# A change to a kernel

A Trainium2 kernel in raw Bass. Each change is traced through the code before it is run; then its result is given, and at the end why.

## The inputs

From the reference program:

~~~python
D_MODEL = 1024
BATCH = 1
SEQ = 1024
DEPTH = 1
PLE_DIM = 256
EPS = 1e-6
N_HEADS = 8
QK_NOPE = 64
QK_ROPE = 32
QK_HEAD = QK_NOPE + QK_ROPE
V_HEAD = 64
Q_LORA = 256
KV_LORA = 128
ROPE_THETA = 10000.0
Q_BLOCK = 128
ATTN_WIDTH = N_HEADS * V_HEAD
POOL_WINDOWS = (2, 4, 8, 16)
POOL_GROUPS = 4
POOL_WIDTH = 512
POOL_GROUP_DIM = POOL_WIDTH // POOL_GROUPS
N_EXPERTS = 32
TOP_K = 4
D_EXPERT = 1024
SWIGLU_ALPHA = 1.702
SWIGLU_LIMIT = 7.0
EXPERT_BLOCK = 128
IN_SPLITS = (Q_LORA, Q_LORA + KV_LORA, Q_LORA + KV_LORA + QK_ROPE,
             Q_LORA + KV_LORA + QK_ROPE + POOL_WIDTH)
IN_PROJ_WIDTH = Q_LORA + KV_LORA + QK_ROPE + POOL_WIDTH + 2 * D_MODEL
kernel_name = "hybrid_mla_pool_moe_ple_block"
~~~

The reference program's inputs, by name, type and shape:

~~~text
x: float32 [1, 1024, 1024]
p: float32 [1, 1, 1024, 256]
positions: int32 [1, 1024]
g_mix: float32 [1, 1024]
w_in: float32 [1, 1024, 2976]
g_q_lat: float32 [1, 256]
w_q_b: float32 [1, 256, 768]
g_kv_lat: float32 [1, 128]
w_kv_b: float32 [1, 128, 1024]
g_q_head: float32 [1, 96]
g_k_nope: float32 [1, 64]
g_k_rope: float32 [1, 32]
w_pool: float32 [1, 4, 128, 128]
pool_scale: float32 [1, 512]
w_attn_out: float32 [1, 512, 1024]
w_pool_out: float32 [1, 512, 1024]
w_o: float32 [1, 1024, 1024]
g_ffn: float32 [1, 1024]
w_router: float32 [1, 1024, 32]
b_router: float32 [1, 32]
w_gate_up: float32 [1, 32, 1024, 2048]
b_gate_up: float32 [1, 32, 2048]
w_down: float32 [1, 32, 1024, 1024]
b_down: float32 [1, 32, 1024]
g_ple: float32 [1, 1024]
w_ple_gate: float32 [1, 1024, 1024]
w_ple: float32 [1, 256, 1024]
~~~

## The kernel

This version passes the check below. Parts that the changes do not touch are left out, as marked.

~~~python
from contextlib import ExitStack
import numpy as np
import concourse.bass as bass
from concourse import mybir
ALU = mybir.AluOpType
ACT = mybir.ActivationFunctionType
AX = mybir.AxisListType
F32 = mybir.dt.float32
BF16 = mybir.dt.bfloat16
I32 = mybir.dt.int32
U32 = mybir.dt.uint32
P = 128
# ... lines 13 to 16 left out
TOP_K = 4
POOL_WINDOWS = (2, 4, 8, 16)
NEG = -1e30
BANK = 512
WIDTHS = (160, 156, 152, 148, 144, 140, 136, 132, 128)
WIDTH = WIDTHS[0]
# ... lines 23 to 37 left out
def nothing(n, b):
    pass
def pair_loop(eng, tiles, body, first=0):
# ... lines 41 to 43 left out
def view(arena, start, *dims):
    flat = arena[:, start:start + int(np.prod(dims))]
    if len(dims) == 1:
        return flat
    names = "abc"[:len(dims)]
    return flat.rearrange(
        f"p ({' '.join(names)}) -> p {' '.join(names)}", **{n: d for n, d in zip(names, dims)})
def build(nc, x, p, positions, g_mix, w_in, g_q_lat, w_q_b, g_kv_lat, w_kv_b, g_q_head, g_k_nope,
          g_k_rope, w_pool, pool_scale, w_attn_out, w_pool_out, w_o, g_ffn, w_router, b_router,
          w_gate_up, b_gate_up, w_down, b_down, g_ple, w_ple_gate, w_ple, out):
    S, D = x.shape[1:]
    T = S // P
    K = D // P
# ... lines 57 to 67 left out
    E = w_router.shape[2]
    FF = w_down.shape[2]
    KF = FF // P
# ... lines 71 to 76 left out
    ROWS = S * TOP_K
# ... lines 78 to 84 left out
    y_dram = nc.dram_tensor("expert_rows", [S * TOP_K + WIDTH, D], F32).ap()
    item_dram = nc.dram_tensor("items", [ITEM_ROWS, ITEM_FIELDS], I32).ap()
    with ExitStack() as top:
        def sb(name, shape, dt=F32, ctx=top):
            return ctx.enter_context(nc.sbuf_tensor(name, shape, dt))
# ... lines 90 to 92 left out
        arena_a = sb("arena_a", [P, 8192])
# ... lines 94 to 105 left out
        def wait_value(eng, sem, value):
            if not isinstance(value, int):
                value = eng.to_reg(value)
                eng.wait_ge(always, 1)
            eng.wait_ge(sem, value)
# ... lines 111 to 129 left out
            def sem(n):
                if n not in sems:
                    sems[n] = ctx.enter_context(nc.semaphore(f"{name}_{n}"))
                return sems[n]
# ... lines 134 to 136 left out
        def front():
            ctx, sem = stage("front")
            PAD = POOL_WINDOWS[-1]
            with ctx:
# ... lines 141 to 190 left out
                with nc.Block() as block:
                    @block.sync
                    def _(sp):
                        sp.dma_start(xt[0], x2d[0:P, :]).then_inc(sem("x0"), 16)
                        sp.dma_start(gain_row[:, :], g_mix[0].partition_broadcast(P)).then_inc(sem("gain"), 16)
# ... lines 196 to 213 left out
                    def _(pool):
# ... lines 215 to 227 left out
                        pool.dma_start(g_qh, g_q_head[0].partition_broadcast(P)).then_inc(sem("g_small"), 16)
                        pool.dma_start(g_kn, g_k_nope[0].partition_broadcast(P)).then_inc(sem("g_small"), 16)
                        pool.dma_start(g_kr, g_k_rope[0].partition_broadcast(P)).then_inc(sem("g_small"), 16)
# ... lines 231 to 241 left out
                        pool.sem_inc(sem("rotated"), 2)
# ... lines 243 to 493 left out
                    def _(dve):
# ... lines 495 to 500 left out
                        def angles():
# ... lines 502 to 519 left out
                            for part in (c1, c2, c3):
                                dve.wait_ge(sem("v"), v)
                                dve.scalar_tensor_tensor(ang, turns, -part, ang, ALU.mult, ALU.add).then_inc(sem("v"), 1)
                                dve.scalar_tensor_tensor(ang_c, turns_c, -part, ang_c, ALU.mult, ALU.add).then_inc(sem("v"), 1)
# ... lines 524 to 575 left out
                        def windows(n):
# ... lines 577 to 583 left out
                            for j in range(G):
                                into, lo = sums[j % 2], 2 * shift - 1
# ... lines 586 to 591 left out
                            for g, window in enumerate(POOL_WINDOWS):
                                first = PAD + (window if n == 0 else 0)
# ... lines 594 to 626 left out
        def attend():
            ctx, sem = stage("att")
            with ctx:
# ... lines 630 to 646 left out
                with nc.Block() as block:
# ... lines 648 to 652 left out
                    def _(pool):
# ... lines 654 to 665 left out
                        pool.sem_inc(sem("fetched"), 1)
# ... lines 667 to 682 left out
                    def _(pe):
# ... lines 684 to 691 left out
                        def scores(h, b, s):
# ... lines 693 to 696 left out
                            width = (s + 1) * P
# ... lines 698 to 754 left out
                    def _(act):
                        def keep_q(h, b):
                            for j, (src, dst, half) in enumerate(fills(h, b)):
                                wait_value(act, sem("qk_psum"), 4 * h + (j + 1))
                                act.activation(dst[0:HD, half * BANK:(half + 1) * BANK], turn[half][0:HD, :], ACT.Copy).then_inc(sem("qk_kept"), 1)
# ... lines 760 to 844 left out
        def merge():
            ctx, sem = stage("merge")
            with ctx:
# ... lines 848 to 854 left out
                with nc.Block() as block:
                    @block.sync
                    def _(sp):
# ... lines 858 to 861 left out
                        def load(c, b):
                            s = sem(f"w{b}")
                            sp.dma_start(wga[b], w_in[:, columns(GATE_A, c)].rearrange("(k p) n -> p k n", p=P)).then_inc(s, 16)
                            sp.dma_start(wgp[b], w_in[:, columns(GATE_P, c)].rearrange("(k p) n -> p k n", p=P)).then_inc(s, 16)
                            sp.dma_start(wya[b], w_attn_out[:, columns(0, c)].rearrange("(k p) n -> p k n", p=P)).then_inc(s, 16)
                            sp.dma_start(wyp[b], w_pool_out[:, columns(0, c)].rearrange("(k p) n -> p k n", p=P)).then_inc(s, 16)
# ... lines 868 to 877 left out
                    def _(pe):
# ... lines 879 to 891 left out
                        for n in (0, 1):
                            for j, (src, kk) in enumerate(((attnT, KA), (mixedT, KO))):
                                for k in range(kk):
                                    m = pe.matmul(banks[4 * n + 2 + j][:, :], wy_first[j][:, k, :], src[:, k, n * BANK:(n + 1) * BANK],
                                                  start=(k == 0), stop=(k == kk - 1))
                            m.then_inc(sem("psum_full"), 1)
                        with pe.Fori(0, K // 2 - 1) as i:
# ... lines 899 to 902 left out
                    def _(act):
# ... lines 904 to 909 left out
                        with act.Fori(0, K // 2 - 1) as i:
# ... lines 911 to 914 left out
                    def _(dve):
# ... lines 916 to 927 left out
                        with dve.Fori(0, K // 2 - 1) as i:
# ... lines 929 to 932 left out
                    def _(pool):
                        def column(c, b):
                            for n in (0, 1):
                                wait_value(pool, sem("psum_read"), 2 * c + (n + 1))
                                pool.tensor_tensor(mT[:, bass.ds(c, 1), n * BANK:(n + 1) * BANK].rearrange("p o s -> p (o s)"),
                                                   prod[n][0], prod[n][1], ALU.add).then_inc(sem("merged"), 1)
                        pair_loop(pool, K, column)
        CW = 4 * P
        CT = CW // P
# ... lines 942 to 944 left out
        wd = view(arena_w, 2 * K * FF, KF, D)
        w_gu_here = [top.enter_context(nc.semaphore(f"w_gu{c}")) for c in range(CH)]
        w_dn_here = top.enter_context(nc.semaphore("w_dn"))
        def load_gate_up(eng, e, c):
            for w, at in ((wg, c * CW), (wu, FF + c * CW)):
                eng.dma_start(w[c], w_gate_up[bass.ds(e, 1)][:, :, at:at + CW].rearrange("o (k p) n -> p (o k) n", p=P)).then_inc(w_gu_here[c], 16)
        def load_down(eng, e):
            eng.dma_start(wd, w_down[bass.ds(e, 1)].rearrange("o (k p) n -> p (o k) n", p=P)).then_inc(w_dn_here, 16)
        REST = WIDTH - P
        xg = view(arena_a, 0, D)
        QUARTERS = P // REST
        QW = D // QUARTERS
        xq = view(arena_a, D, QW)
        idx_a = view(arena_m, 11 * WIDTH + 32, 1).bitcast(I32)
        idx_b = view(arena_m, 11 * WIDTH + 33, 1).bitcast(I32)
        idx_q = view(arena_m, 11 * WIDTH + 34, 1).bitcast(I32)
        rows_listed, rows_here, rows_split = (top.enter_context(nc.semaphore(n)) for n in ("rows_listed", "rows_here", "rows_split"))
        h2_quarters = h2_dram.rearrange("s (q w) -> (s q) w", w=QW)
        def gather_rows(pool, slot, i):
            pool.dma_start(idx_a, list_dram[bass.ds(slot, P), :]).then_inc(rows_listed, 16)
            for q in range(QUARTERS):
                pool.dma_start(idx_b[q * REST:(q + 1) * REST, :], list_dram[bass.ds(slot + P, REST), :]).then_inc(rows_listed, 16)
            wait_value(pool, rows_listed, 80 * i)
            pool.tensor_scalar(idx_q, idx_b, float(QUARTERS), quarter[:, :], ALU.mult, ALU.add).then_inc(rows_split, 1)
            pool.indirect_dma_start(xg, None, h2_dram, bass.IndirectOffsetOnAxis(idx_a, 0)).then_inc(rows_here, 16)
            wait_value(pool, rows_split, i)
            pool.indirect_dma_start(xq, None, h2_quarters, bass.IndirectOffsetOnAxis(idx_q, 0)).then_inc(rows_here, 16)
        tok = view(arena_h, 5120, T).bitcast(I32)
        part = view(arena_h, 5130, 1)
        base = view(arena_h, 5536, E)
        start_e = view(arena_h, 6048, E)
        dst = [view(arena_h, 5576 + 4 * b, TOP_K).bitcast(I32) for b in (0, 1)]
        tokb = [view(arena_h, 5584 + b, 1).bitcast(I32) for b in (0, 1)]
        top_all = view(arena_h, 5632, T, 8)
        slot_all, e_all, row_all = (view(arena_a, 7168 + T * TOP_K * j, T, TOP_K) for j in range(3))
        scattered, idx_here = (top.enter_context(nc.semaphore(n)) for n in ("scattered", "idx_here"))
        def route():
            ctx, sem = stage("route")
            with ctx:
                w_out = view(arena_w, 2 * K * FF, K, D)
                xt = [view(arena_a, D * b, D) for b in (0, 1)]
                x1 = [view(arena_a, D * (2 + b), D) for b in (0, 1)]
                h2 = [view(arena_a, D * (4 + b), D) for b in (0, 1)]
                junk = view(arena_a, D * 6, D)
# ... lines 989 to 997 left out
                idxf = view(arena_h, 5200, TOP_K)
                onehot = view(arena_h, 5248, TOP_K, E)
                taken = view(arena_h, 5376, TOP_K, E)
                slot_e = view(arena_h, 5504, E)
                destf = view(arena_h, 5568, TOP_K)
# ... lines 1003 to 1008 left out
                with nc.Block() as block:
                    @block.sync
                    def _(sp):
                        sp.dma_start(gain_row[:, :], g_ffn[0].partition_broadcast(P)).then_inc(sem("gain"), 16)
# ... lines 1013 to 1015 left out
                        sp.dma_start(b_r, b_router[0].partition_broadcast(P)).then_inc(sem("w_r"), 16)
# ... lines 1017 to 1019 left out
                        sp.sem_inc(sem("rows_free"), 2)
                        for n in range(T):
# ... lines 1022 to 1026 left out
                            sp.dma_start(x1_dram[n * P:(n + 1) * P, :], x1[b]).then_inc(sem("stored"), 16)
                            sp.dma_start(h2_dram[n * P:(n + 1) * P, :], h2[b]).then_inc(sem("stored"), 16)
                            sp.wait_ge(sem("stored"), 32 * n + 32)
                            sp.sem_inc(sem("rows_free"), 1)
# ... lines 1031 to 1033 left out
                    def _(pool):
                        pool.memset(zeros, 0).then_inc(sem("zeros"), 1)
                        pool.iota(tok, pattern=[[P, T]], base=0, channel_multiplier=1).then_inc(sem("consts"), 1)
                        pool.iota(part, pattern=[[1, 1]], base=0, channel_multiplier=1,
# ... lines 1038 to 1051 left out
                        def fetch(n, b):
                            if not isinstance(n, int):
                                wait_value(pool, sem("x1_psum"), n - 1)
                            pool.tensor_copy(mts[b], mT[:, :, bass.ds(n * P, P)]).then_inc(sem("fetched"), 1)
                        def scatter(n, b, last=False):
                            pool.tensor_copy(tokb[b], tok[:, bass.ds(n, 1)]).then_inc(sem("tokb"), 1)
                            wait_value(pool, sem("dst"), n + 1)
                            wait_value(pool, sem("tokb"), n + 1)
                            for j in range(TOP_K):
                                pool.indirect_dma_start(list_dram, bass.IndirectOffsetOnAxis(dst[b][:, j:j + 1], 0), tokb[b], None
                                                        ).then_inc(scattered, 16)
                            if not last:
                                wait_value(pool, scattered, 64 * n + 64)
                                pool.sem_inc(sem("dst_free"), 1)
                        pool.sem_inc(sem("dst_free"), 2)
# ... lines 1067 to 1069 left out
                        with pool.Fori(0, T // 2 - 1) as i:
# ... lines 1071 to 1074 left out
                        pool.wait_ge(sem("stored"), 32 * T)
                        pool.wait_ge(idx_here, 2)
                        pool.indirect_dma_start(xg, None, h2_dram, bass.IndirectOffsetOnAxis(idx_a, 0)).then_inc(rows_here, 16)
                        pool.indirect_dma_start(xq, None, h2_quarters, bass.IndirectOffsetOnAxis(idx_q, 0)).then_inc(rows_here, 16)
                    @block.tensor
                    def _(pe):
                        def project(n, b, between):
# ... lines 1082 to 1086 left out
                            for part in range(4):
                                j = part // 2
                                for k in range(part % 2 * K // 2, (part % 2 + 1) * K // 2):
                                    m = pe.matmul(banks[2 * b + j][:, :], tile[:, k, :], w_out[:, k, j * BANK:(j + 1) * BANK],
                                                  start=(k == 0), stop=(k == K - 1))
                                if part == 3:
                                    m.then_inc(sem("x1_psum"), 1)
                                if between and part:
                                    between[part - 1](n - 1, 1 - b)
# ... lines 1096 to 1112 left out
                        with pe.Fori(0, T // 2 - 1) as i:
# ... lines 1114 to 1127 left out
                    def _(act):
# ... lines 1129 to 1137 left out
                        with act.Fori(0, T // 2 - 1) as i:
# ... lines 1139 to 1145 left out
                    def _(dve):
# ... lines 1147 to 1154 left out
                        then(dve.tensor_scalar(start_e, iota_e[:, :], float(S), None, ALU.mult))
# ... lines 1156 to 1158 left out
                        def norm(n, b):
# ... lines 1160 to 1162 left out
                            for j in (0, 1):
                                half = slice(j * BANK, (j + 1) * BANK)
# ... lines 1165 to 1178 left out
                        def choose(n, b, last=False):
# ... lines 1180 to 1189 left out
                            dve.tensor_copy(top_all[:, bass.ds(n, 1), :].rearrange("p o e -> p (o e)"), top8)
                            step(3, dve.tensor_copy(idxf, idx8[:, 0:TOP_K]))
                            step(4, dve.tensor_tensor(onehot, iota_e[:, :].unsqueeze(1).broadcast_to([P, TOP_K, E]),
                                                      idxf.unsqueeze(2).broadcast_to([P, TOP_K, E]), ALU.is_equal))
# ... lines 1194 to 1199 left out
                            step(6, dve.tensor_tensor(taken, onehot, slot_e.unsqueeze(1).broadcast_to([P, TOP_K, E]), ALU.mult))
# ... lines 1201 to 1206 left out
                            dve.tensor_copy(slot_all[:, bass.ds(n, 1), :].rearrange("p o k -> p (o k)"), destf)
                            dve.tensor_copy(e_all[:, bass.ds(n, 1), :].rearrange("p o k -> p (o k)"), idxf)
# ... lines 1209 to 1212 left out
                        with dve.Fori(0, T // 2 - 1) as i:
# ... lines 1214 to 1223 left out
        pT = view(arena_w, 22 * D, KP, S)
        emb = view(arena_a, 0, T, D)
        emb_made, emb_kept = (top.enter_context(nc.semaphore(n)) for n in ("emb_made", "emb_kept"))
        def embed(pe, n, pair):
            for j, bank in enumerate(pair):
                for k in range(KP):
                    m = pe.matmul(bank[:, :], pT[:, k, n * P:(n + 1) * P], w_emb[:, k, j * BANK:(j + 1) * BANK],
                                  start=(k == 0), stop=(k == KP - 1))
            m.then_inc(emb_made, 1)
        def experts():
            ctx, sem = stage("ex")
            with ctx:
                y_a = view(arena_a, 2 * D, D)
                y_b = view(arena_a, 3 * D, 2, P)
                xT = view(arena_a, 4 * D, K, WIDTH)
                actT = view(arena_a, 4 * D + K * WIDTH, KF, WIDTH)
                gc, sg, gs = ([view(arena_m, WIDTH * (2 * j + b), WIDTH) for b in (0, 1)] for j in range(3))
                uc = [view(arena_m, WIDTH * (8 + j), WIDTH) for j in range(3)]
                bias = view(arena_m, 11 * WIDTH, 3 * K)
                expo = view(arena_h, 5696, T, TOP_K)
# ... lines 1244 to 1248 left out
                NW = len(WIDTHS)
                lo = view(arena_h, 6084, 1)
                bounds = view(arena_h, 6128, NW)
                ranked = view(arena_h, 6096, E)
                wider = view(arena_a, 7168 + 3 * P, NW, E)
                key, cls, oh, first, shift_e, nit = (view(arena_a, 7840 + E * j, E) for j in range(6))
                ahead, items_ahead = (view(arena_h, at, E, E) for at in (6144, 7168))
                oh_all = view(arena_h, 6144, T * TOP_K, E)
                fields = view(arena_h, 6016, ITEM_FIELDS)
                fields_i = view(arena_h, 6032, ITEM_FIELDS).bitcast(I32)
                yT = view(arena_m, 12 * WIDTH, K, P)
# ... lines 1260 to 1281 stand in the diff
                        sp.dma_start(items[:, :], item_dram.rearrange("(o i) f -> o (i f)", o=1)).then_inc(sem("table"), 16)
# ... lines 1283 to 1295 stand in the diff
                        pool.tensor_copy(tokb[1], tok[:, T - 1:T]).then_inc(sem("tokb"), 1)
                        pool.wait_ge(sem("tokb"), 1)
                        for j in range(TOP_K):
                            pool.indirect_dma_start(list_dram, bass.IndirectOffsetOnAxis(dst[1][:, j:j + 1], 0), tokb[1], None
                                                    ).then_inc(scattered, 16)
                        pool.wait_ge(scattered, 64 * T)
                        pool.wait_ge(sem("table"), 32)
                        n = n_items(pool)
                        with pool.Fori(0, n) as i:
                            wait_value(pool, sem("x_psum"), 2 * i + 2)
                            gather_rows(pool, field(pool, i + 1, 1, 0, SLOTS - P), i + 1)
                        wait_value(pool, rows_here, 32 * n + 32)
                    @block.tensor
                    def _(pe):
                        def turn_x(i, rest):
                            wait_value(pe, rows_here, 32 * i + 32)
                            if not isinstance(i, int):
                                wait_value(pe, sem("y_kept"), 3 * i)
                            if rest:
                                for h in (0, 1):
                                    pe.transpose(x_rest[:, h * P:(h + 1) * P], xq[:, h * P:(h + 1) * P], ident[:, :])
                            for j, bank in enumerate(x_bank):
                                for h in range(4):
# ... lines 1319 to 1325 stand in the diff
                                during(f, 0)
                                c, at = f // CT, (f % CT) * P
                                if f % CT == 0:
                                    wait_value(pe, w_gu_here[c], 32 * i + 32)
                                if f >= 3:
                                    wait_value(pe, sem("gu_read"), KF * i + (f - 2))
                                for w, to in ((wg, 0), (wu, WIDTH)):
                                    for k in range(K):
# ... lines 1334 to 1340 stand in the diff
                                return pe.matmul(DN[d % 2][:, 0:width], wd[:, k, d * P:(d + 1) * P], actT[:, k, 0:width],
                                                 start=(k == 0), stop=(k == KF - 1), skip_group_check=True)
                            wait_value(pe, w_dn_here, 16 * i + 16)
                            for k in range(KF - 1):
                                wait_value(pe, sem("act"), KF * i + (k + 1))
                                part(0, k)
                            for k in range(KF // 2):
                                part(1, k)
                            wait_value(pe, sem("act"), KF * i + KF)
                            part(0, KF - 1).then_inc(sem("dn_psum"), 1)
                            for k in range(KF // 2, KF):
                                m = part(1, k)
                            m.then_inc(sem("dn_psum"), 1)
                            wait_value(pe, sem("xT_last"), i + 2)
                            turn_y(K * i + 1, 0, width > P)
                            for d in range(2, K):
                                during(d, 1)
                                wait_value(pe, sem("yT"), K * i + d)
                                for k in range(KF):
                                    m = part(d, k)
                                m.then_inc(sem("dn_psum"), 1)
                                if d == 5:
                                    wait_value(pe, sem("y_kept"), 3 * i + 4)
# ... lines 1364 to 1369 stand in the diff
                            if rest and d % 4 == 3:
                                h = d // 4
                                pe.transpose(YB[:, h * P:(h + 1) * P], yR[:, 4 * h:4 * h + 4, :].rearrange("p k t -> p (k t)"), ident[:, :])
                            pe.transpose(YA[:, at], yT[:, d, :], ident[:, :]).then_inc(sem("y_psum"), 1)
                        def item(i, width):
                            gate_up(i, width)
                            turn_x(i + 1, width > P)
                            down(i, width)
                        bounds = []
                        def read_bound(step, in_down):
                            if in_down or step >= KF - 3:
                                j = len(bounds)
# ... lines 1382 to 1396 stand in the diff
                        for q, bank in enumerate(p_bank):
                            half, k = q // 2, q % 2
                            for j in range(4):
                                m = pe.transpose(bank[:, j * P:(j + 1) * P], p_rows[:, 4 * half + j, k * P:(k + 1) * P], ident[:, :])
                            m.then_inc(sem("p_psum"), 1)
                        pe.wait_ge(sem("pT"), KP)
                        embed(pe, 0, (GU[0], GU[1]))
                    @block.scalar
                    def _(act):
                        def keep_x(i):
                            wait_value(act, sem("x_psum"), 2 * i + 1)
                            act.activation(xT[:, 0:4, 0:P], TX[:, :].rearrange("p (k t) -> p k t", t=P), ACT.Copy).then_inc(sem("xT_first"), 1)
                            if isinstance(i, int) and i == 0:
                                act.wait_ge(sem("x_psum"), 2)
# ... lines 1411 to 1421 stand in the diff
                                at = slice(half * BANK, (half + 1) * BANK)
                                act.activation(y_a[:, at], YA[:, :], ACT.Copy).then_inc(sem("y_kept"), 1)
                            act.activation(y_b.rearrange("p h c -> p (h c)"), YB[:, 0:2 * P], ACT.Copy).then_inc(sem("y_kept"), 1)
                            row = 0 if isinstance(i, int) else field(act, i, 2, 0, ROWS)
                            wait_value(act, sem("y_kept"), 3 * i + 6)
                            act.dma_start(y_dram[bass.ds(row, P), :], y_a).then_inc(sem("stored"), 16)
                            for h in (0, 1):
                                to = y_dram[bass.ds(row + P, REST), h * BANK:(h + 1) * BANK]
                                act.dma_start(to.rearrange("r (j c) -> j r c", c=P), y_b[:, h, :]).then_inc(sem("stored"), 16)
                        act.wait_ge(sem("shifted"), 1)
                        act.activation(expo, expo, ACT.Exp).then_inc(sem("expo"), 1)
                        act.sem_inc(sem("stored"), 48)
                        act.sem_inc(sem("y_kept"), 3)
# ... lines 1435 to 1443 stand in the diff
                        def keep_x(i):
                            wait_value(dve, sem("x_psum"), 2 * i + 2)
                            dve.tensor_copy(xT[:, 4:8, 0:P], x_bank[1][:, :].rearrange("p (k t) -> p k t", t=P)).then_inc(sem("xT_last"), 1)
                        done = [0]
                        def then(instruction):
                            instruction.then_inc(sem("chain"), 1)
                            done[0] += 1
                            dve.wait_ge(sem("chain"), done[0])
                        def item_table():
# ... lines 1453 to 1456 left out
                            dve.tensor_scalar(ranked[:, 0:1], cnt[:, 0:1], float(S), None, ALU.add)
                            for j in range(1, (S + WIDTH - 1) // WIDTH):
                                then(dve.scalar_tensor_tensor(nit, cnt, float(j * WIDTH), nit, ALU.is_gt, ALU.add))
                            for j, w in enumerate(WIDTHS[1:]):
# ... lines 1461 to 1467 left out
                            dve.tensor_reduce(bounds, wider, AX.X, ALU.add)
                            dve.tensor_tensor(items_ahead, ahead, nit.unsqueeze(1).broadcast_to([P, E, E]), ALU.mult)
                            then(dve.tensor_tensor(ahead, ahead, cnt.unsqueeze(1).broadcast_to([P, E, E]), ALU.mult))
                            dve.tensor_reduce(first, items_ahead, AX.X, ALU.add)
                            then(dve.tensor_reduce(row_e, ahead, AX.X, ALU.add))
                            then(dve.tensor_scalar(chunk, first, part, -1.0, ALU.subtract, ALU.mult))
                            then(dve.tensor_tensor(oh, chunk, nit, ALU.is_lt))
                            then(dve.scalar_tensor_tensor(oh, chunk, 0.0, oh, ALU.is_ge, ALU.mult))
                            dve.tensor_scalar(fields[:, 3:4], bounds[:, 0:1], 2.0, None, ALU.max)
                            then(dve.tensor_tensor(of_item, of_expert, oh.unsqueeze(1).broadcast_to([P, 4, E]), ALU.mult))
                            then(dve.tensor_reduce(item, of_item, AX.X, ALU.add))
                            then(dve.tensor_scalar(lo, item[:, 1:2], float(WIDTH), None, ALU.mult))
                            dve.tensor_copy(fields[:, 0:1], item[:, 0:1])
                            dve.scalar_tensor_tensor(fields[:, 1:2], item[:, 0:1], float(S), lo, ALU.mult, ALU.add)
                            dve.tensor_tensor(fields[:, 2:3], item[:, 3:4], lo, ALU.add)
                            for j in range(1, NW):
                                then(dve.scalar_tensor_tensor(fields[:, 3 + j:4 + j], fields[:, 2 + j:3 + j], 1.0, bounds[:, j:j + 1],
                                                              ALU.add, ALU.max))
                            dve.tensor_copy(fields_i, fields).then_inc(sem("fields"), 1)
                        def gates_and_rows():
                            dve.wait_ge(sem("expo"), 1)
                            then(dve.tensor_reduce(esum, expo, AX.X, ALU.add))
                            then(dve.reciprocal(ersum, esum))
                            then(dve.tensor_tensor(gates_all[:, :, :], expo, ersum.unsqueeze(2).broadcast_to([P, T, TOP_K]), ALU.mult))
                            then(dve.tensor_tensor(shift_e, row_e, start_e, ALU.subtract))
                            then(dve.tensor_tensor(oh_all, iota_e[:, :].unsqueeze(1).broadcast_to([P, T * TOP_K, E]),
                                                   e_all.rearrange("p t k -> p (t k)").unsqueeze(2).broadcast_to([P, T * TOP_K, E]), ALU.is_equal))
                            then(dve.tensor_tensor(oh_all, oh_all, shift_e.unsqueeze(1).broadcast_to([P, T * TOP_K, E]), ALU.mult))
# ... lines 1496 to 1502 stand in the diff
                            dve.tensor_copy(bias[:, 2 * KF:2 * KF + K], bias_dn[:, bass.ds(e * K, K)]).then_inc(sem("bias"), 1)
                            wait_value(dve, sem("bias"), i + 1)
                            def swiglu(f):
                                wait_value(dve, sem("sg"), KF * i + (f + 1))
                                dve.tensor_tensor(gs[f % 2], gc[f % 2], sg[f % 2], ALU.mult).then_inc(sem("gs"), 1)
# ... lines 1508 to 1514 stand in the diff
                                                  ALU.add, ALU.min).then_inc(sem("gu_read"), 1)
                                if f:
# ... lines 1517 to 1522 stand in the diff
                                    wait_value(dve, sem("y_psum"), K * i + 1)
                                dve.tensor_scalar(yR[:, d, :], DN[d % 2][:, P:WIDTH], bias[:, 2 * KF + d:2 * KF + d + 1], None, ALU.add)
                                dve.tensor_scalar(yT[:, d, :], DN[d % 2][:, 0:P], bias[:, 2 * KF + d:2 * KF + d + 1], None, ALU.add
                                                  ).then_inc(sem("yT"), 1)
                            wait_value(dve, sem("yT"), K * i + (K + 1))
                        dve.memset(yR[:, :, :], 0.0)
                        dve.memset(yT[:, :, :], 0.0).then_inc(sem("yT"), 1)
                        dve.tensor_tensor(expo, top_all[:, :, 0:TOP_K], top_all[:, :, 0:1].broadcast_to([P, T, TOP_K]),
                                          ALU.subtract).then_inc(sem("shifted"), 1)
                        item_table()
# ... lines 1533 to 1541 stand in the diff
                            dve.tensor_copy(pT[:, k, half * BANK:(half + 1) * BANK], bank[:, :]).then_inc(sem("pT"), 1)
        def combine():
            ctx, sem = stage("comb")
            with ctx:
                w_gate = view(arena_h, 0, K, D)
                yg = [[view(arena_w, D * (4 * b + j), D) for j in range(TOP_K)] for b in (0, 1)]
                x1, xn, outt, xnT_flat = ([view(arena_w, D * (8 + 2 * j + b), D) for b in (0, 1)] for j in range(4))
                x2 = [view(arena_w, D * (16 + b), D) for b in range(3)]
                sig, junk = view(arena_w, D * 19, D), view(arena_m, 0, D)
                dst = [view(arena_w, D * 20 + 4 * b, TOP_K).bitcast(I32) for b in (0, 1)]
                gts = [view(arena_w, D * 20 + 8 + 4 * b, TOP_K) for b in (0, 1)]
# ... lines 1553 to 1556 left out
                halves = [slice(j * BANK, (j + 1) * BANK) for j in (0, 1)]
                def pieces(n):
                    if n < T - 1:
                        return halves
                    return [halves[0], slice(BANK, BANK + BANK // 2), slice(BANK + BANK // 2, D)]
                def gate_into(n, j, part):
                    bank = gate_banks[n % 2][j] if j < 2 else gate_banks[(n + 1) % 2][0]
                    return bank[:, 0:part.stop - part.start]
                xnT = [view(arena_w, D * (14 + b), K, P) for b in (0, 1)]
                with nc.Block() as block:
                    @block.sync
                    def _(sp):
                        def load(n):
                            if n >= 2:
                                sp.wait_ge(sem("summed"), n - 1)
                            sp.dma_start(x1[n % 2], x1_dram[n * P:(n + 1) * P, :]).then_inc(sem(f"x{n % 2}"), 16)
                        load(0)
                        sp.wait_ge(sem("y0_3"), 16)
                        load(1)
                        load(2)
                        for n in range(T):
                            if n + 3 < T:
                                load(n + 3)
                            for j, part in enumerate(pieces(n)):
                                sp.wait_ge(sem("out"), 2 * n + j + 1)
                                sp.dma_start(out2d[n * P:(n + 1) * P, part], outt[n % 2][:, part]).then_inc(sem(f"stored{n % 2}"), 16)
# ... lines 1583 to 1585 left out
                    def _(pool):
                        for n in range(T):
# ... lines 1588 to 1593 left out
                            for j in range(TOP_K):
                                pool.indirect_dma_start(yg[b][j], None, y_dram[0:ROWS, :], bass.IndirectOffsetOnAxis(dst[b][:, j:j + 1], 0)
                                                        ).then_inc(sem(f"y{b}_{j}"), 16)
                    @block.vector
                    def _(dve):
                        def sum_rows(n):
# ... lines 1600 to 1603 left out
                            for j in range(TOP_K):
                                last = j == TOP_K - 1
                                dve.wait_ge(sem(f"y{b}_{j}"), 16 * (n // 2 + 1))
                                if j:
                                    dve.wait_ge(sem("part"), 3 * n + j)
                                dve.scalar_tensor_tensor(x2[n % 3], yg[b][j], gts[b][:, j:j + 1], x1[b] if j == 0 else x2[n % 3],
                                                         ALU.mult, ALU.add).then_inc(sem("summed" if last else "part"), 1)
# ... lines 1611 to 1615 left out
                        def keep(n):
                            dve.wait_ge(sem("xnT_psum"), n + 1)
                            dve.tensor_copy(xnT_flat[n % 2][:, halves[1]], TB[1][:, :]).then_inc(sem("xnT_dve"), 1)
                        def finish(n):
# ... lines 1620 to 1622 left out
                            if n >= 2:
                                dve.wait_ge(sem(f"stored{b}"), 32 * (n // 2))
                            for j, part in enumerate(pieces(n)):
                                dve.wait_ge(sem("sig"), 2 * n + j + 1)
                                dve.tensor_tensor(outt[b][:, part], emb[:, n, part], sig[:, part], ALU.mult).then_inc(sem("gated"), 1)
                                dve.wait_ge(sem("gated"), 2 * n + j + 1)
                                dve.tensor_tensor(outt[b][:, part], outt[b][:, part], x2[n % 3][:, part], ALU.add).then_inc(sem("out"), 1)
# ... lines 1630 to 1643 left out
                    def _(act):
# ... lines 1645 to 1651 left out
                        def keep(n):
                            act.wait_ge(sem("xnT_psum"), n + 1)
                            act.activation(xnT_flat[n % 2][:, halves[0]], TB[0][:, :], ACT.Copy).then_inc(sem("xnT_act"), 1)
                        def keep_embedding(n):
                            act.wait_ge(emb_made, n + 1)
                            for half, bank in zip(halves, emb_banks[n]):
                                act.activation(emb[:, n, half], bank[:, :], ACT.Copy).then_inc(emb_kept, 1)
                        def gate(n):
                            if n:
                                act.wait_ge(sem("out"), 2 * n)
                            for j, part in enumerate(pieces(n)):
                                act.wait_ge(sem("gate_psum"), 2 * n + j + 1)
                                act.activation(sig[:, part], gate_into(n, j, part), ACT.Sigmoid).then_inc(sem("sig"), 1)
# ... lines 1665 to 1681 left out
                    def _(pe):
# ... lines 1683 to 1694 left out
                        def gate(n, j):
                            part = pieces(n)[j]
                            if j == 2:
                                pe.wait_ge(sem("sig"), 2 * n)
                            for k in range(K):
                                m = pe.matmul(gate_into(n, j, part), xnT[n % 2][:, k, :], w_gate[:, k, part],
# ... lines 1701 to 1728 left out
INS = ["x", "p", "positions", "g_mix", "w_in", "g_q_lat", "w_q_b", "g_kv_lat", "w_kv_b", "g_q_head",
       "g_k_nope", "g_k_rope", "w_pool", "pool_scale", "w_attn_out", "w_pool_out", "w_o", "g_ffn",
       "w_router", "b_router", "w_gate_up", "b_gate_up", "w_down", "b_down", "g_ple", "w_ple_gate", "w_ple"]
# ... lines 1732 to 1745 left out
~~~

## The check

Each version is built for the chip and then run in the instruction-level simulator with its race detector on. The run must end, and the outputs must be finite and agree with the reference within bounds. A version can fail by a data race, a semaphore race, a deadlock, NaN or inf, wrong values, a read of memory that it has not written, or a refusal by the build. The simulator fills memory that was never written with NaN and refuses most reads of bytes that still belong to an earlier tile.

## Change 1, to the kernel above

~~~diff
--- before.py
+++ after.py
@@ -1260,22 +1260,30 @@
                 yR = view(arena_m, 12 * WIDTH + K * P, K, REST)
                 GU, TX, DN, YA, YB = banks[0:3], banks[3], banks[4:6], banks[6], banks[7]
                 x_rest, x_bank = YB, (TX, YA)
-                p_bank = (TX, GU[2], DN[0], DN[1])
+                bias_row = view(arena_a, 6656, D)
+                halves = [slice(j * BANK, (j + 1) * BANK) for j in (0, 1)]
+                NARROW = len(WIDTHS) - 2
+                p_bank = (TX, GU[2], YA, YB)
                 def field(eng, i, f, lo, hi):
                     where = i * ITEM_FIELDS + f
                     return eng.value_load(items[0:1, bass.ds(where, 1)], min_val=lo, max_val=hi)
+                def first_narrow(eng):
+                    return field(eng, 0, 3 + NARROW, NARROW + 2, E + S * TOP_K // WIDTH)
                 def n_items(eng):
                     return field(eng, 0, 2 + len(WIDTHS), E, E + S * TOP_K // WIDTH)
                 with nc.Block() as block:
                     @block.sync
                     def _(sp):
-                        def load(i):
+                        def load(i, is_narrow=False):
                             e = field(sp, i, 0, 0, E - 1)
                             for c in range(CH):
-                                wait_value(sp, sem("gu_psum"), KF * i + (CT * c + CT - KF))
+                                wait_value(sp, sem("gu_psum"), KF * i + (CT * c + CT))
                                 load_gate_up(sp, e, c)
                             wait_value(sp, sem("dn_psum"), K * i)
                             load_down(sp, e)
+                            if is_narrow:
+                                wait_value(sp, sem("y_kept"), 3 * i + 3)
+                                sp.dma_start(bias_row, b_down[0][bass.ds(e, 1)].partition_broadcast(P).rearrange("p o d -> p (o d)")).then_inc(sem("bias_row"), 16)
                         sp.wait_ge(sem("fields"), 1)
                         sp.dma_start(item_dram, fields_i[0:ITEM_ROWS, :]).then_inc(sem("table"), 16)
                         sp.wait_ge(sem("table"), 16)
@@ -1283,13 +1291,19 @@
                         load_down(sp, 0)
                         sp.wait_ge(sem("table"), 32)
                         load(1)
+                        sp.sem_inc(sem("bias_row"), 32)
                         sp.wait_ge(sem("dests"), 1)
                         sp.dma_start(view(arena_h, 0, K, D), w_ple_gate.rearrange("(k p) n -> p k n", p=P)).then_inc(sem("ple"), 16)
                         sp.dma_start(w_emb, w_ple.rearrange("(k p) n -> p k n", p=P)).then_inc(sem("ple"), 16)
                         sp.dma_start(p_rows, p2d.rearrange("(t p) n -> p t n", p=P)).then_inc(sem("ple"), 16)
                         sp.dma_start(gain_row[:, :], g_ple[0].partition_broadcast(P)).then_inc(sem("ple"), 16)
-                        with sp.Fori(2, n_items(sp)) as i:
+                        narrow = first_narrow(sp)
+                        with sp.Fori(2, narrow) as i:
                             load(i)
+                            sp.sem_inc(sem("bias_row"), 16)
+                        with sp.Fori(narrow, n_items(sp)) as i:
+                            load(i, True)
+                        wait_value(sp, sem("bias_row"), 16 * n_items(sp))
                         sp.wait_ge(sem("ple"), 64)
                     @block.gpsimd
                     def _(pool):
@@ -1319,7 +1333,7 @@
                                     d = 4 * j + h
                                     m = pe.transpose(bank[:, h * P:(h + 1) * P], xg[:, d * P:(d + 1) * P], ident[:, :])
                                 m.then_inc(sem("x_psum"), 1)
-                        def gate_up(i, width, during=nothing):
+                        def gate_up(i, width, during=nothing, pending=True):
                             wait_value(pe, sem("xT_first"), 2 * i + 2)
                             wait_value(pe, sem("xT_last"), i + 1)
                             for f in range(KF):
@@ -1334,7 +1348,7 @@
                                         m = pe.matmul(GU[f % 3][:, to:to + width], w[c][:, k, at:at + P], xT[:, k, 0:width],
                                                       start=(k == 0), stop=(k == K - 1), skip_group_check=True)
                                 m.then_inc(sem("gu_psum"), 1)
-                                if f == 0:
+                                if f == 0 and pending:
                                     turn_y(K * i, K - 1, True)
                         def down(i, width, during=nothing):
                             def part(d, k):
@@ -1364,6 +1378,21 @@
                                 if d == 4:
                                     wait_value(pe, sem("xT_first"), 2 * i + 4)
                                 turn_y(K * i + d, d - 1, width > P)
+                        def down_rows(i):
+                            def part(j, k):
+                                return pe.matmul(DN[j][:, :], actT[:, k, 0:P], wd[:, k, halves[j]], start=(k == 0), stop=(k == KF - 1))
+                            wait_value(pe, w_dn_here, 16 * i + 16)
+                            wait_value(pe, sem("y_kept"), 3 * i + 3)
+                            for k in range(KF - 1):
+                                wait_value(pe, sem("act"), KF * i + (k + 1))
+                                part(0, k)
+                            for k in range(KF // 2):
+                                part(1, k)
+                            wait_value(pe, sem("act"), KF * i + KF)
+                            part(0, KF - 1).then_inc(sem("dn_psum"), K // 2)
+                            for k in range(KF // 2, KF):
+                                m = part(1, k)
+                            m.then_inc(sem("dn_psum"), K // 2)
                         def turn_y(before, d, rest):
                             wait_value(pe, sem("yT"), before + 1)
                             at = slice((d % 4) * P, (d % 4 + 1) * P)
@@ -1382,15 +1411,20 @@
                                 if j == 0:
                                     pe.wait_ge(sem("table"), 32)
                                 bounds.append(field(pe, 0, 3 + j, j + 2, E + S * TOP_K // WIDTH))
+                        pe.sem_inc(sem("gu_psum"), KF)
                         turn_x(0, True)
                         gate_up(0, WIDTH, read_bound)
                         turn_x(1, True)
                         down(0, WIDTH, read_bound)
                         n = bounds[-1]
-                        for first, end, width in zip([1] + bounds[:-1], bounds, WIDTHS):
+                        for first, end, width in zip([1] + bounds[:-2], bounds[:-1], WIDTHS):
                             with pe.Fori(first, end) as i:
                                 item(i, width)
-                        turn_y(K * n, K - 1, True)
+                        turn_y(K * bounds[NARROW], K - 1, True)
+                        with pe.Fori(bounds[NARROW], n) as i:
+                            gate_up(i, P, pending=False)
+                            turn_x(i + 1, False)
+                            down_rows(i)
                         pe.wait_ge(sem("ple"), 64)
                         wait_value(pe, sem("xT_first"), 2 * n + 2)
                         wait_value(pe, sem("gu_read"), KF * n)
@@ -1411,11 +1445,17 @@
                                 act.activation(xT[:, 4:8, 0:P], x_bank[1][:, :].rearrange("p (k t) -> p k t", t=P), ACT.Copy).then_inc(sem("xT_last"), 1)
                             act.activation(xT[:, :, P:WIDTH].rearrange("p (j h) r -> p h j r", h=2),
                                            x_rest[:, 0:2 * P].rearrange("p (h j r) -> p h j r", h=2, r=REST), ACT.Copy).then_inc(sem("xT_first"), 1)
-                        def expert_item(i):
+                        def expert_item(i, is_narrow=False):
                             for f in range(KF):
                                 wait_value(act, sem("gc"), KF * i + (f + 1))
                                 act.activation(sg[f % 2], gc[f % 2], ACT.Sigmoid, scale=SWIGLU_ALPHA).then_inc(sem("sg"), 1)
                             keep_x(i + 1)
+                            if is_narrow:
+                                row = field(act, i, 2, 0, ROWS)
+                                wait_value(act, sem("y_kept"), 3 * i + 6)
+                                for lo, hi in ((0, 48), (48, 96), (96, P)):
+                                    act.dma_start(y_dram[bass.ds(row + lo, hi - lo), :], y_a[lo:hi, :]).then_inc(sem("stored"), 16)
+                                return
                             wait_value(act, sem("stored"), 48 * i + 48)
                             for half in (0, 1):
                                 wait_value(act, sem("y_psum"), K * i + (4 * half + 5))
@@ -1435,9 +1475,11 @@
                         keep_x(0)
                         expert_item(0)
                         act.wait_ge(sem("table"), 32)
-                        n = n_items(act)
-                        with act.Fori(1, n) as i:
+                        narrow, n = first_narrow(act), n_items(act)
+                        with act.Fori(1, narrow) as i:
                             expert_item(i)
+                        with act.Fori(narrow, n) as i:
+                            expert_item(i, True)
                         wait_value(act, sem("stored"), 48 * n + 48)
                     @block.vector
                     def _(dve):
@@ -1496,7 +1538,7 @@
                             then(dve.tensor_reduce(row_all.rearrange("p t k -> p (t k)"), oh_all, AX.X, ALU.add))
                             then(dve.tensor_tensor(row_all, row_all, slot_all, ALU.add))
                             dve.tensor_copy(dest_all[:, :, :], row_all).then_inc(sem("dests"), 1)
-                        def expert_item(i):
+                        def expert_item(i, is_narrow=False):
                             e = 0 if isinstance(i, int) else field(dve, i, 0, 0, E - 1)
                             dve.tensor_copy(bias[:, 0:KF], bias_gu[:, bass.ds(e * (2 * KF), KF)])
                             dve.tensor_scalar(bias[:, KF:2 * KF], bias_gu[:, bass.ds(e * (2 * KF) + KF, KF)], 1.0, None, ALU.add)
@@ -1508,7 +1550,7 @@
                                 wait_value(dve, sem("gs"), KF * i + (f + 1))
                                 dve.scalar_tensor_tensor(actT[:, f, :], uc[f % 3], 1.0 - SWIGLU_LIMIT, gs[f % 2], ALU.max, ALU.mult).then_inc(sem("act"), 1)
                             for f in range(KF):
-                                wait_value(dve, sem("gu_psum"), KF * i + (f + 1))
+                                wait_value(dve, sem("gu_psum"), KF * i + (f + 1 + KF))
                                 bank = GU[f % 3]
                                 dve.tensor_scalar(gc[f % 2], bank[:, 0:WIDTH], bias[:, f:f + 1], SWIGLU_LIMIT, ALU.add, ALU.min).then_inc(sem("gc"), 1)
                                 dve.tensor_scalar(uc[f % 3], bank[:, WIDTH:2 * WIDTH], bias[:, KF + f:KF + f + 1], 1.0 + SWIGLU_LIMIT,
@@ -1517,6 +1559,14 @@
                                     swiglu(f - 1)
                             swiglu(KF - 1)
                             keep_x(i + 1)
+                            if is_narrow:
+                                wait_value(dve, sem("bias_row"), 16 * i + 16)
+                                wait_value(dve, sem("stored"), 48 * i + 48)
+                                for j in (0, 1):
+                                    wait_value(dve, sem("dn_psum"), K * i + K // 2 * (j + 1))
+                                    dve.tensor_tensor(y_a[:, halves[j]], DN[j][:, :], bias_row[:, halves[j]], ALU.add).then_inc(sem("y_kept"), 1 + j)
+                                wait_value(dve, sem("y_kept"), 3 * i + 6)
+                                return
                             for d in range(K):
                                 wait_value(dve, sem("dn_psum"), K * i + (d + 1))
                                 if d == 0:
@@ -1533,9 +1583,11 @@
                         expert_item(0)
                         gates_and_rows()
                         dve.wait_ge(sem("table"), 32)
-                        n = n_items(dve)
-                        with dve.Fori(1, n) as i:
+                        narrow, n = first_narrow(dve), n_items(dve)
+                        with dve.Fori(1, narrow) as i:
                             expert_item(i)
+                        with dve.Fori(narrow, n) as i:
+                            expert_item(i, True)
                         for q, bank in enumerate(p_bank):
                             half, k = q // 2, q % 2
                             dve.wait_ge(sem("p_psum"), q + 1)
~~~

### Trace

1. The hunks in order:
   - Names: `bias_row` at arena_a 6656, `halves`, `NARROW` = 7; `p_bank` moves from DN[0], DN[1] to YA, YB; `first_narrow` is added.
   - SP: the `gu_psum` thresholds rise by KF; narrow loads add a `bias_row` DMA behind a `y_kept` wait; the loop splits at `narrow`.
   - PE `gate_up`: a `pending` flag guards `turn_y`.
   - PE: `down_rows` is new, on DN and `dn_psum`.
   - PE driver: `gu_psum` is primed by KF, the last width gets its own loop, and the final `turn_y` moves ahead of it.
   - ACT: a narrow path stores `y_a` in three DMAs. Its loop splits.
   - DVE: `gu_psum` waits rise by KF; a narrow path writes `y_a` and increments `y_kept`; its loop splits.

2. Constants: K = 8, KF = 8, CT = 4, T = 8, D = 1024, E = 32, WIDTHS has 9 entries. `first_narrow` reads field 10 and `n_items` field 11. The table writes fields 3..11 with each at least the previous plus 1, so with b = bounds[7], b ≥ 9 and n > b. `zip([1] + bounds[:-2], bounds[:-1], WIDTHS)` gives eight pairs, widths 160 to 132. The ninth, 128, is the narrow loop. The split agrees on every engine.

3. Does the KF shift of `gu_psum` hold? PE adds 8 before its first matmul. DVE at i = 0, f = 0 waits for 9, the first real increment. SP load(1), chunk 0, waits 8 + 4 = 12, four real increments, as 4 did before. Closed.

4. `bias_row` placement: actT starts at 4096 + 1280 = 5376 and ends at 6656, so the row follows it, 6656..7680. It lies over slot_all, e_all, row_all (7168..7264) and part of `wider` (7552..7840). DVE reads these in `item_table` and `gates_and_rows`, both before its item 1. The first DMA waits `y_kept` 3b+3 with b ≥ 9; that count follows `y_psum`, which follows DVE's `yT` of later items. SP also waits for `dests`. The printed readers close it.

5. `bias_row` counts: 32 primed, 16 per item from 2 on, so after load i the total is 32 + 16(i−1) = 16i+16, exactly DVE's wait. Can two such DMAs be in flight? Load i waits `y_kept` 3i+3. For i−1 narrow that needs DVE's adds for item i−1, which waited for 16i. They are serial, and the same wait protects the row against overwrite during its read. The final total is 16n, SP's last wait. Closed.

6. Crossing from wide to narrow: ACT's item b−1 waits `y_psum` 8b+1. The new `turn_y(K * bounds[NARROW], K - 1, True)` supplies it before `gate_up(b, P, pending=False)`. `turn_x(b+1, False)` waits `y_kept` 3b+3, which is 3 primed plus 3 for each of b items. It then writes TX and YA. No cycle appears: load b needs only item b−1 finished, and PE performs that last `turn_y` without the weights of b.

7. `down_rows(i)`: out is actT columns (128 tokens) against wd (128 × 512), one bank for each j. DN[0] and DN[1] are separate banks, so each `start` clears only its own, as the Trainium skill's PSUM page states for the zero region. The wait `y_kept` 3i+3 covers DVE's DN reads of item i−1 (+1, then +2). `dn_psum` climbs by 4 and 4, meeting DVE's 8i+4 and 8i+8. Engine increments of 4 and 2 are new; the skill overview lists compute increments as 1, while the printed code shows nothing that refuses another amount. No failure is established from this.

8. `y_a`: DVE writes it after `stored` 48i+48, that is after every store of item i−1. ACT stores after `y_kept` 3i+6, with three DMAs of 16 = 48. Rows 0..48..96..128 cover the item. A store overlapping the next item's rows is ordered through `stored`. The operand pair DN (PSUM) plus bias_row (SBUF) has one PSUM tensor input, legal on VectorE.

9. In narrow trips ACT's `keep_x` still copies `x_rest` from YB into xT columns P..WIDTH. YB holds earlier transposes, written and finite, and those xT columns feed no narrow result because `gate_up` uses 0:P. DVE's later columns of GU are likewise discarded: actT is consumed only at 0:P. Those GU columns still hold values from earlier wide items. Harmless.

10. The moved `p_bank`: which waits release TX, GU[2], YA, YB before the tail transposes? Line numbers show the loop `for q, bank in enumerate(p_bank)` directly after the hunk's waits: `ple` 64, `xT_first` 2n+2, `gu_read` KF*n.
    - TX: read by ACT in `keep_x(n)`, ahead of the `xT_first` increments. Covered.
    - GU[2]: covered by `gu_read` 8n.
    - YB: read by ACT's second activation of `keep_x(n)`, which brings `xT_first` to 2n+2. Covered.
    - YA: read by DVE in `keep_x(n)`: `dve.tensor_copy(xT[:, 4:8, 0:P], x_bank[1]...).then_inc(sem("xT_last"), 1)`. This brings `xT_last` to n+1.

11. Does PE meet `xT_last` n+1 by any route? In the last narrow trip i = n−1:
    - `gate_up` waits `xT_last` i+1 = n, the previous copy.
    - `turn_x(n, False)` then writes YA and raises `x_psum` to 2n+2.
    - `down_rows(n−1)` waits `w_dn_here`, `y_kept` 3n and `act` 8n. `y_kept` 3n belongs to item n−2. `act` 8n comes from `swiglu(KF - 1)`, which DVE issues before `keep_x(i + 1)`.
    - In the wide `down`, `wait_value(pe, sem("xT_last"), i + 2)` gave exactly this release; `down_rows` has no counterpart.

    Could ACT carry the order? ACT's `keep_x(n)` waits only `x_psum` 2n+1, not `xT_last`, and its later wait on `y_kept` 3n+3 comes after the `xT_first` increments. `ple` comes from DMAs queued earlier. The wait `pT` KP stands after the p transposes. No route exists.

12. So PE's transposes for q = 2 write YA while nothing orders them after DVE's read of YA in `keep_x(n)`. On a typical schedule DVE's copy may finish during the five remaining 512-column matmuls and q = 0, 1, but that is timing only. A late DVE would also share the bank with a TensorE write, which the skill's PSUM page names a collision. YA carried no such tail write earlier; DN did, behind a `yT` wait.

13. Weighing: the counters, the loop split, DN reuse, `bias_row` and the stores close. The unordered pair on YA stands on every schedule as a missing edge and is reached once, at the tail of the experts stage. Values would probably still agree. The forecast is that the race detector reports DVE's read of YA against PE's p transpose; the remaining doubt is whether the detector flags an access pair separated only by time.

Verdict before the run: it fails with a data race (chance of passing: 17 in 100).

### Result

The version failed with a data race.

~~~text
PsumBankConflict: PSUM bank conflict (core 0): PE WRITE(bank6) and the earlier DVE READ(bank6) both use PSUM bank 6, partitions 0-31, and nothing orders them: the earlier instruction is DVE instruction #2345 and engine PE is only synchronized with DVE instructions through #2344.
Prior Instruction I-9304 : DVE TensorCopy wait:S[ex_x_psum]>=R[DVE_tmp_9300] out=[dt.float32@arena_a_set+4736:[[8192, 128], [160, 4], [1, 128]]] in=[dt.float32@bank6_set:[[512, 128], [1, 512]]]  update:S[ex_xT_last]++1
Current Instruction I-8436 :  PE Matmult out=[dt.float32@bank6_set:[[512, 128], [1, 128]]] in=[dt.float32@ident_set:[[128, 128], [1, 128]], dt.float32@arena_m_set+7168:[[8192, 128], [1, 128]]] start_tensor_calc=True stop_tensor_calc=True is_transpose=True tile_size=(128, 128) tile_position=(0, 0) 
~~~

## Trying a fix

Steps 10 to 12 found it: bank6 is YA; DVE instruction #2345 is the `keep_x(n)` copy into arena_a+4736 (`xT[:, 4:8, 0:P]`), incrementing `xT_last`; PE's transpose is q = 2, ordered only through #2344. PE must wait for `xT_last` n + 1 before the tail.

~~~diff
--- before.py
+++ after.py
@@ -1428,4 +1428,5 @@
                         pe.wait_ge(sem("ple"), 64)
                         wait_value(pe, sem("xT_first"), 2 * n + 2)
+                        wait_value(pe, sem("xT_last"), n + 1)
                         wait_value(pe, sem("gu_read"), KF * n)
                         for q, bank in enumerate(p_bank):
~~~

ACT makes the first `xT_last` increment in `keep_x(0)`, and DVE makes one for each of the n items, so n + 1 is reached and names exactly the copy reported. That copy needs only `x_psum` 2n+2, which PE has already raised in `turn_x(n, False)`, so no cycle arises. TX, GU[2] and YB keep their own releases. The remaining risk is a second fault in the tail or in `combine`, which the first run did not reach. Chance of passing: 91 in 100.

The patched version passed the check.

The pass confirms that the added wait orders the tail; the patched version was not run on a chip. It cures the fault, and gives up the overlap of q = 0 and 1, which do not write YA, with the copy. "PE must wait for `xT_last` n + 1 before the tail" is too strong: a wait ahead of q = 2 would do, and `y_kept` 3n+3 also follows the copy on DVE. "That copy needs only `x_psum` 2n+2" omits `swiglu(KF - 1)` ahead of it; PE has met its `act` 8n.

## Why change 1 failed

A new writer of a PSUM bank has to be ordered after the last reads, on every other engine, of that bank in the quadrants it writes; the page that step 12 names gives the reason for a chip: a TensorE write and a VectorE read on one bank and quadrant at once raise `PSUM_COLLISION`, and the read mostly gets wrong data. Before the change, `down` waited for `xT_last` i+2 ahead of its YA writes, and the tail's `p` transposes used DN in place of YA and YB. Whether the two overlap on a chip was not run.

The trace in hindsight. The forecast was right, and step 11 decided it. Step 12's "YA carried no such tail write earlier" holds only for the `p` transposes: the removed tail line `turn_y(K * n, K - 1, True)` wrote YA, behind `yT` 8n+1 and after the `xT_last` wait in `down`. Step 13's "Values would probably still agree" is a guess that no run tested. The pass of the patched version settles, for the simulator, step 7's doubt about increments of 4 and 2; the failing run's message settles step 13's doubt whether the detector flags a pair separated only by time.

To carry over: when a PSUM bank gets a new writer, list its last read in the same `Block` on every other engine, in the quadrants that the writer touches, and find the wait that puts the writer after that read: on the reader's own increment, on that of a later compute or drain instruction of the same engine, or on an increment of another engine that has itself waited for one of these; where a new loop body replaces an old one, check which of the old body's waits had supplied it.
